# A change to a kernel

A Trainium2 kernel in raw Bass. Each change is traced through the code before it is run; then its result is given, and at the end why.

## The inputs

From the reference program:

~~~python
D_MODEL = 1024
BATCH = 1
SEQ = 256
DEPTH = 2
CHUNK = 64
N_MIXERS = 4
Q_BLOCK = 128
EPS = 1e-6
GMLP_CHUNK = 128
GMLP_WIDTH = 1024
GMLP_GROUPS = 8
GMLP_GROUP_DIM = GMLP_WIDTH // GMLP_GROUPS
DIFF_HEADS = 8
DIFF_HEAD_DIM = 64
DIFF_V_DIM = 2 * DIFF_HEAD_DIM
FOX_HEADS = 16
FOX_HEAD_DIM = 64
RNN_WIDTH = 1280
RNN_BLOCKS = 16
RNN_BLOCK_DIM = RNN_WIDTH // RNN_BLOCKS
RNN_CONV = 4
RGLRU_C = 8.0
D_FF = 2816
FFN_CONV = 3
REL_BUCKETS = 32
REL_MAX_DIST = 128
N_A = (DEPTH - 0 + N_MIXERS - 1) // N_MIXERS
N_B = (DEPTH - 1 + N_MIXERS - 1) // N_MIXERS
N_C = (DEPTH - 2 + N_MIXERS - 1) // N_MIXERS
N_D = (DEPTH - 3 + N_MIXERS - 1) // N_MIXERS
DEPTH_2 = 1
D_MIX = D_MODEL
MLA_HEADS = 8
MLA_NOPE = 64
MLA_ROPE = 32
MLA_V = 64
MLA_Q_RANK = 384
MLA_KV_RANK = 256
ROPE_BASE = 10000.0
MOBA_HEADS = 8
MOBA_HEAD_DIM = 64
MOBA_BLOCK = 256
MOBA_TOPK = 3
FFN_RES = 0.5
NEG_INF = -1e30
D_IN = sum(IN_SPLITS)
D_CAT = MLA_HEADS * MLA_V + MOBA_HEADS * MOBA_HEAD_DIM
def setup_inputs(seed=0):
    out = dict(first_inputs(seed))
    for name, value in second_inputs(seed + 1).items():
        if name != "x":
            out[name + "_2"] = value
    return out
def setup_inputs(seed=0):
    import zlib
    import numpy as np
    out = dict(_drawn_inputs(seed))
    spreads = {}
    factors = {'ffn_conv_b': 4.255,
     'ffn1_norm_2': 8.0,
     'mix_norm_2': 8.0,
     'mla_q_norm_2': 8.0,
     'mla_kv_norm_2': 8.0,
     'ffn2_norm_2': 23.134,
     'final_norm_2': 7.412}
    for name, (base, spread) in spreads.items():
        noise = np.random.default_rng([zlib.crc32(name.encode()), seed]).standard_normal(out[name].shape)
        drawn = base * np.exp(spread * noise) if base else spread * noise
        out[name] = __import__('jax').numpy.asarray(drawn.astype(out[name].dtype))
    for name, factor in factors.items():
        out[name] = (out[name] * factor).astype(out[name].dtype)
    return out
~~~

## The kernel

This version passes the check below. Parts that the changes do not touch are left out, as marked.

~~~python
import math
from contextlib import ExitStack
import concourse.bass as bass
from concourse import mybir
F32 = mybir.dt.float32
F32R = mybir.dt.float32r
I32 = mybir.dt.int32
ALU = mybir.AluOpType
ACT = mybir.ActivationFunctionType
AX_X = mybir.AxisListType.X
P = 128
T = 256
TT = T // P
D = 1024
KT = D // P
FF = 2816
NF = FF // P
W = 1024
RAWS = 5
RING = 8
EPS = 1e-6
NEG = -1.0e30
HEADS = 8
DIFF_D = 64
QD, RD = 96, 32
ROT = 64
Q_RANK, KV_RANK = 384, 256
SC = P + T
LAMBDA_INIT = 0.8 - 0.6 * math.exp(-0.3 * 1)
REL = 384
WARM = 6
GMLP = 0
FFN0 = GMLP + 3 * KT
DIFF = FFN0 + 3 * NF
FFN1 = DIFF + 4 * KT
FFN2 = FFN1 + 3 * NF
MIX = FFN2 + 3 * NF
FFN3 = MIX + 32
PANELS = FFN3 + 3 * NF
STARTS = [GMLP, FFN0, DIFF, FFN1, FFN2, MIX, FFN3, PANELS]
POST = (1, 2, 3, 4)
RESIDUAL = {5: 0.5, 6: 1.0, 7: 0.5}
C_LNG = 0
C_LNB = C_LNG + KT
C_QN = C_LNB + KT
C_KVN = C_QN + Q_RANK // P
C_SUB = C_KVN + KV_RANK // P
C_CONV = C_SUB + 1
N_PAR = C_CONV + 2 * NF * 8
K_ID, K_PERM, K_MASK, K_INV = 0, P, 2 * P, 2 * P + SC
N_CST = K_INV + 1
G_PRE, G_POST = 0, 8
def _ffn_order():
    seq = [("x", q) for q in range(4)]
    for f in range(2, NF):
        seq += [("g", f), ("u", f)]
        if 4 <= f < NF - 1:
            seq.append(("d", f - 4))
    return seq + [("d", f) for f in range(NF - 5, NF)]
FFN_ORDER = _ffn_order()
FFN_AT = {name: i for i, name in enumerate(FFN_ORDER)}
def build_program(nc, io):
    with ExitStack() as ctx:
        def sb(name, shape, dt=F32):
            return ctx.enter_context(nc.sbuf_tensor(name, shape, dt))
        def ps(name, shape):
            return ctx.enter_context(nc.psum_tensor(name, shape, F32))
        def sem(name):
            return ctx.enter_context(nc.semaphore(name))
        raw = sb("raw", [P, RAWS, W])
        WH = sb("w_high", [P, RING, W], F32R)
        WL = sb("w_low", [P, RING, W], F32R)
        h = sb("h", [P, TT, D])
        X2 = sb("x_parts", [P, KT, 2, T], F32R)
        AH = sb("a_high", [P, KT, T], F32R)
        AL = sb("a_low", [P, KT, T], F32R)
        c4h = sb("c4_high", [P, T], F32R)
        c4l = sb("c4_low", [P, T], F32R)
        gP = sb("gain_post", [P, D])
        gN = sb("gain_pre", [P, D])
        big1 = sb("big1", [P, 2048])
        big2 = sb("big2", [P, 2048])
        big3 = sb("big3", [P, HEADS * SC])
        w3 = sb("w3", [P, 3, 2 * 2 * SC])
        qk = sb("qk", [P, 2, 2, T])
        otk = sb("otk", [P, 2, TT, P])
        dist = sb("dist", [P, SC])
        cosk, sink, facq = (sb(n, [P, T]) for n in ("cosk", "sink", "facq"))
        krt, rot = sb("krt", [P, T]), sb("rot", [P, T])
        CRs, rkvs = sb("cr", [P, T]), sb("rkv", [P, T])
        par = sb("par", [P, N_PAR])
        cst = sb("cst", [P, N_CST])
        ones = sb("ones", [P, P])
        diag = sb("diag", [P, 4, P])
        rtc = sb("rtc", [P, 4])
        stdc = sb("stdc", [P, 4])
        eps = sb("eps", [P, 1])
        junk = sb("junk", [P, 40])
        ss1, ss2 = sb("ss1", [P, TT, 2]), sb("ss2", [P, TT, 2])
        bt1, sd1, rs1 = (sb(n, [P, TT]) for n in ("bt1", "sd1", "rs1"))
        bt, sd2, rs2 = (sb(n, [P, TT]) for n in ("bt", "sd2", "rs2"))
        g0 = sb("g0", [P, KT])
        lnst = sb("lnst", [P, TT, 2, 6])
        lnmv = sb("lnmv", [P, TT, 2])
        lnsd = sb("lnsd", [P, TT])
        lnr = sb("lnr", [P, TT])
        nm, sm, rs = (sb(n, [P, 2, 4]) for n in ("nm", "sm", "rs"))
        lamc = sb("lamc", [P, 2])
        ss = sb("ss", [P, TT, HEADS])
        ssd = sb("ssd", [P, TT, HEADS])
        ssr = sb("ssr", [P, TT, HEADS])
        lams = sb("lams", [P, 4])
        subg = sb("subg", [P, 1])
        lamrow = sb("lamrow", [P, 4, DIFF_D])
        posi = sb("posi", [P, T + TT], I32)
        posb = sb("posb", [P, 2, T + TT], I32)
        Y = ps("Y", [P, 4, 512])
        G = ps("G", [P, 4, 512])
        Z, PB = G[:, 2, :], G[:, 3, :]
        ident = cst[:, K_ID:K_ID + P]
        wa, wb, wc = (w3[:, i, :].rearrange("p (a b c) -> p a b c", a=2, b=2) for i in range(3))
        xn = w3[:, 1:3, :].rearrange("p a b -> p (a b)")[:, 0:TT * D].rearrange("p (t d) -> p t d", t=TT)
        posf = w3[:, 0, 0:3 * (T + TT)].rearrange("p (a b) -> p a b", a=3)
        vg = big1[:].rearrange("p (t c) -> p t c", t=TT)
        sg = big1[:].rearrange("p (k t) -> p k t", k=KT)
        u8 = big2[:].rearrange("p (k t) -> p k t", k=KT)
        xT = big2[:].rearrange("p (k t) -> p k t", k=KT)
        sqj = big2[:].rearrange("p (t d) -> p t d", t=TT)
        first2 = big1[:, 0:2 * 512].rearrange("p (t c) -> p t c", t=TT)
        wsT = big3[:, 0:D]
        off = big3[:, D:2 * D].rearrange("p (g t) -> p g t", g=KT)
        bsrow = big3[:, 2 * D:3 * D]
        bias = big3[:].rearrange("p (e c) -> p e c", e=HEADS)
        otok = big2[:].rearrange("p (t e d) -> p t e d", t=TT, e=HEADS)
        mobaV = big1[:, 0:1024].rearrange("p (t c) -> p t c", t=TT)
        mlaV = big1[:, 1024:2048].rearrange("p (t c) -> p t c", t=TT)
        qT = big2[:].rearrange("p (e t) -> p e t", e=HEADS)
        kT = big3[:, 0:2048].rearrange("p (e t) -> p e t", e=HEADS)
        craw = w3[:, 0, 0:5 * T].rearrange("p (k t) -> p k t", k=5)
        csq = w3[:, 1, 0:5 * T].rearrange("p (k t) -> p k t", k=5)
        CR, rkv = CRs[:], rkvs[:]
        relw = otk[:].rearrange("p a b c -> p (a b c)")[0:32, 0:HEADS + REL]
        lamp = otk[:, 1, :, 0:DIFF_D]
        relt = qk[:].rearrange("p a b c -> p (a b c)")[0:HEADS, 0:REL]
        CH = [AH[:, k, :] for k in range(4)] + [c4h[:]]
        CL = [AL[:, k, :] for k in range(4)] + [c4l[:]]
        def tok(t):
            return slice(t * P, (t + 1) * P)
        def half(c):
            return slice(c * 512, (c + 1) * 512)
        def x_half(part, t, c):
            return X2[:, 4 * c:4 * c + 4, part, tok(t)]
        def y_half(t, c):
            return Y[:, 2 * t + c, :].rearrange("p (j q) -> p j q", j=4)
        ld = [sem(f"landed{s}") for s in range(RAWS)]
        hi = sem("high_split")
        lo = sem("low_split")
        used = sem("panels_used")
        x_in = [sem(f"x_in{t}") for t in range(TT)]
        xt_in = [sem(f"xT_in{q}") for q in range(4)]
        g0_in, gn_in, gp_in = sem("gain_first_in"), sem("gain_pre_in"), sem("gain_post_in")
        par_in, cst_in, ws_in, rel_in, pos_in, lam_in, out_sem = (
            sem(n) for n in ("par_in", "cst_in", "ws_in", "rel_in", "pos_in", "lam_in", "out_stored"))
        consts = sem("consts_set")
        x0h, x0l, rs0_r, d0_r, r0_ps, r0_r = (
            sem(n) for n in ("x0_high", "x0_low", "rs0_r", "diag0_r", "spread0", "spread0_r"))
        fx_ps, fx_r, fx_T = sem("first_two_ps"), sem("first_two_r"), sem("first_two_turned")
        ws_masked, rowsum_r, off_r = sem("ws_masked"), sem("rowsum_r"), sem("off_r")
        relt_ps, relt_r, rel_wr, rel_rd, bias_r = (
            sem(n) for n in ("relt_ps", "relt_r", "rel_written", "rel_read", "bias_r"))
        pos_r, ang_r, sin_r, tab_r, dist_r = (sem(n) for n in ("pos_r", "ang_r", "sin_r", "tables_r", "dist_r"))
        lam_s, lam_e = sem("lam_sums"), sem("lam_exp")
        y_done, y_sq, yg_r, yb_r, y_std, h_r = (
            sem(n) for n in ("y_done", "y_squares", "y_gained", "yb_r", "y_std", "h_r"))
        h_sq0, h_sq1, bt_r, h_std, xn_r, xt_r, xh_r, xl_r, out_r = (
            sem(n) for n in ("h_squares0", "h_squares1", "bt_r", "h_std", "xn_r", "x_turned", "xh_r", "xl_r", "out_r"))
        tap2, taps, ac_r, pr, hh, hl = (
            sem(n) for n in ("tap2", "taps_r", "gated", "product", "hid_high", "hid_low"))
        v_ps, vg_r, mv_s, lnsd_r, vhat_r, u_sc, u_r, m_r, vp_r, s_r = (
            sem(n) for n in ("v_first", "vg_r", "mean_var", "lnsd_r", "vhat_r", "u_scaled", "u_r", "mixed_r", "vp_r", "s_r"))
        ah, al = sem("a_high_r"), sem("a_low_r")
        v_r, qk_r, sc_r, nm_r, ex_r, at_r, T_r, pt_r, pv_r, ov_r, ss_r, ot_r = (
            sem(n) for n in ("v_r", "qk_r", "scores_r", "negmax_r", "exp_r", "attn_r", "turned", "turned_r",
                             "pv_r", "ov_r", "ss_r", "out_turned"))
        ssd_r, on_r = sem("ssd_r"), sem("on_r")
        cu_r, csq_r, cms, cstd, cdiag, cbc, ch_r, cl_r, kr_ps, kr_r = (
# ... lines 187 to 190 left out
        scratch = nc.dram_tensor("rel_rows", [HEADS, 16 * REL], F32)
        scratch_ap = scratch.ap()
        block = ctx.enter_context(nc.Block())
        def linker(eng, s):
            n = [0]
            def link(ins):
                n[0] += 1
                ins.then_inc(s, 1)
                eng.wait_ge(s, n[0])
            return link
        Q_DONE = [(qu_ps, 1), (qu_ps, 2), (qu_ps, 3), (used, MIX + 21)]
        K_DONE = [(ku_ps, 1), (used, MIX + 22), (ku_ps, 2), (used, MIX + 23)]
        def seen_turns(a, m):
            return a if a < HEADS else HEADS + 2 * (a - HEADS) + m
        def quarter(b, t, c):
            return 4 * (b - 1) + 2 * t + c + 1
        def eighth(b, t):
            return 2 * (b - 1) + t + 1
# ... lines 209 to 211 left out
            def load(n):
                if n >= RAWS:
                    sp.wait_ge(lo, n - RAWS + 1)
                sp.dma_start(raw[:, n % RAWS, :], panels[n]).then_inc(ld[n % RAWS], 16)
            def gains(b):
                if b > 1:
                    sp.wait_ge(xn_r, 4 * (b - 1))
                sp.dma_start(gN[:], io["gains"][G_PRE + b:G_PRE + b + 1, :].to_broadcast([P, D])).then_inc(gn_in, 16)
                if b in POST:
                    if b > 1:
                        sp.wait_ge(h_r, 4 * (b - 1))
                    sp.dma_start(gP[:], io["gains"][G_POST + b - 1:G_POST + b, :].to_broadcast([P, D]))\
                        .then_inc(gp_in, 16)
            def x_part(q):
                sp.dma_start(xT[:, 2 * q:2 * q + 2, :], io["xT"][:, 2 * q:2 * q + 2, :]).then_inc(xt_in[q], 16)
# ... lines 227 to 246 left out
            def table_rows(a):
                src = bass.AP(scratch, P - 1 - 16 * a, [[REL - 1, 16], [16 * REL, HEADS], [1, T]])
                sp.dma_start(bias[16 * a:16 * a + 16, :, P:SC], src).then_inc(rel_rd, 16)
# ... lines 250 to 267 left out
        def _(pool):
            link = linker(pool, pc)
            g = nc.gpsimd
            g.memset(ones[:], 1.0)
            g.memset(eps[:], EPS).then_inc(consts, 1)
            pool.wait_ge(consts, 1)
# ... lines 274 to 315 left out
        def _(act):
            s = nc.scalar
            made = [0]
            def upto(last):
                for n in range(made[0], min(last, PANELS - 1) + 1):
                    if n >= RING:
                        act.wait_ge(used, n - RING + 1)
                    act.wait_ge(ld[n % RAWS], 16 * (n // RAWS) + 16)
                    s.copy(WH[:, n % RING, :], raw[:, n % RAWS, :]).then_inc(hi, 1)
                    made[0] = n + 1
            loads = [-1]
            def preload(func):
                loads[0] += 1
                s.activation(junk[:, loads[0]:loads[0] + 1], eps[:], func)
            def y_square(b, t, c):
                if c:
                    act.wait_ge(yg_r, quarter(b, t, 0))
                elif t == 0:
                    act.wait_ge(y_done, b)
                else:
                    act.wait_ge(used, STARTS[b])
                s.activation(sqj[:, t, half(c)], Y[:, 2 * t + c, :], ACT.Square,
                             accum_out=ss1[:, t, c:c + 1]).then_inc(y_sq, 1)
            def y_root(b, t):
                act.wait_ge(y_sq, quarter(b, t, 1))
                act.wait_ge(yb_r, eighth(b, t))
                s.activation(sd1[:, t:t + 1], ss1[:, t, 1:2], ACT.Sqrt, bias=bt1[:, t:t + 1], scale=1.0 / D)\
                    .then_inc(y_std, 1)
# ... lines 344 to 355 left out
            def x_high(b, t, c):
                act.wait_ge(xt_r, quarter(b, t, c))
                s.copy(x_half(0, t, c), y_half(t, c)).then_inc(xh_r, 1)
# ... lines 359 to 379 left out
            def first_two(ph, base):
                for t in range(TT):
                    if t == 0:
                        act.wait_ge(fx_ps, ph + 1)
                    else:
                        act.wait_ge(used, base + 4)
                    s.copy(first2[:, t, :], G[:, t, :]).then_inc(fx_r, 1)
                    upto(base + 7 + t)
# ... lines 388 to 392 left out
                def gap(left):
                    todo = min(target, PANELS - 1) + 1 - made[0]
                    upto(made[0] - 1 + -(-todo // left))
# ... lines 396 to 416 left out
            def ffn(ph, base, with_conv):
                upto(base + 4)
                first_two(ph, base)
                for f in range(NF):
                    c0 = C_CONV + (ph * NF + f) * 8
                    hidden(ph, base, f, (lambda c, c0=c0: par[:, c0 + c:c0 + c + 1]) if with_conv else None)
                preload(ACT.Sqrt)
                upto(base + 3 * NF + 2)
# ... lines 425 to 435 left out
            def turned_out(a, m):
                act.wait_ge(T_r, seen_turns(a, m) + 1)
                s.copy(wc[:, a % 2, 1 if a < HEADS else m, :], PB[:, 0:SC]).then_inc(pt_r, 1)
            act.dma_start(g0[:], io["gain_first"]).then_inc(g0_in, 16)
            act.wait_ge(consts, 1)
            def x0_high(q):
                act.wait_ge(xt_in[q], 16)
                for k in (2 * q, 2 * q + 1):
                    s.activation(X2[:, k, 0, :], xT[:, k, :], ACT.Copy, scale=g0[:, k:k + 1]).then_inc(x0h, 1)
# ... lines 445 to 473 left out
            def gate_u(k):
                act.wait_ge(u_sc, k + 1)
                s.activation(u8[:, 2 * k:2 * k + 2, :], u8[:, 2 * k:2 * k + 2, :], ACT.Gelu_apprx_tanh)\
                    .then_inc(u_r, 1)
            def high_s(k):
                act.wait_ge(s_r, k + 1)
                s.copy(AH[:, k, :], sg[:, k, :]).then_inc(ah, 1)
# ... lines 481 to 498 left out
            boundary(1, ACT.Gelu_apprx_tanh)
            ffn(0, FFN0, True)
            act.wait_ge(lam_s, 1)
            preload(ACT.Exp)
# ... lines 503 to 513 left out
            def squares_out(e):
                act.wait_ge(ov_r, e + 1)
                for t in range(TT):
                    last = s.activation(rot[:, t * P:(t + 1) * P], otok[:, t, e, :], ACT.Square,
                                        accum_out=ss[:, t, e:e + 1])
                return last
            def rms_out(first, end, n):
                preload(ACT.Sqrt)
                act.wait_ge(ac, n)
                s.activation(ssd[:, :, first:end], ss[:, :, first:end], ACT.Sqrt, bias=eps[:], scale=1.0 / P)\
                    .then_inc(ssd_r, 1)
            def high_head(e):
                act.wait_ge(ot_r, e + 1)
                s.activation(AH[:, e, :], G[:, e % 2, 0:T], ACT.Copy, scale=subg[:]).then_inc(ah, 1)
# ... lines 528 to 555 left out
            boundary(3, ACT.Gelu_apprx_tanh)
            ffn(1, FFN1, True)
            boundary(4, ACT.Silu)
            ffn(2, FFN2, False)
            B = MIX
# ... lines 561 to 580 left out
            def cast(a):
                act.wait_ge(ot_r, a + 1)
                s.copy(AH[:, a - 4 if a < 12 else a - 12, :], PB[:, 0:T]).then_inc(ah, 1)
            exps(8)
            turned_out(8, 0), turned_out(8, 1)
# ... lines 586 to 620 left out
        def _(dve):
# ... lines 622 to 624 left out
            def upto(last):
                for n in range(made[0], min(last, PANELS - 1) + 1):
                    dve.wait_ge(hi, n + 1)
                    v.tensor_tensor(WL[:, n % RING, :], raw[:, n % RAWS, :], WH[:, n % RING, :].bitcast(F32),
                                    ALU.subtract).then_inc(lo, 1)
                    made[0] = n + 1
            def y_gained(b, t, c):
                if c == 0:
                    dve.wait_ge(y_sq, quarter(b, t, 0))
                elif t == 0:
                    dve.wait_ge(gp_in, 16 * b)
                    dve.wait_ge(y_done, b)
                else:
                    dve.wait_ge(used, STARTS[b])
                v.tensor_tensor(xn[:, t, half(c)], Y[:, 2 * t + c, :], gP[:, half(c)], ALU.mult).then_inc(yg_r, 1)
            def y_half_mean(b, t):
                v.tensor_scalar(bt1[:, t:t + 1], ss1[:, t, 0:1], 1.0 / D, EPS, ALU.mult, ALU.add).then_inc(yb_r, 1)
            def h_add(b, t):
                dve.wait_ge(y_std, eighth(b, t))
                link(v.reciprocal(rs1[:, t:t + 1], sd1[:, t:t + 1]))
                dve.wait_ge(yg_r, quarter(b, t, 1))
                for c in range(2):
                    v.scalar_tensor_tensor(out=h[:, t, half(c)], in0=xn[:, t, half(c)], scalar=rs1[:, t:t + 1],
                                           in1=h[:, t, half(c)], op0=ALU.mult, op1=ALU.add).then_inc(h_r, 1)
            def h_plus_y(b, t):
                if t == 0:
                    dve.wait_ge(y_done, b)
                else:
                    dve.wait_ge(used, STARTS[b])
                for c in range(2):
                    v.scalar_tensor_tensor(out=h[:, t, half(c)], in0=Y[:, 2 * t + c, :], scalar=RESIDUAL[b],
                                           in1=h[:, t, half(c)], op0=ALU.mult, op1=ALU.add).then_inc(h_r, 1)
            def half_mean(b, t):
                dve.wait_ge(h_sq0, 2 * b + t + 1)
                v.tensor_scalar(bt[:, t:t + 1], ss2[:, t, 0:1], 1.0 / D, EPS, ALU.mult, ALU.add).then_inc(bt_r, 1)
            def x_normed(b, t):
                dve.wait_ge(h_std, 2 * b + t + 1)
                link(v.reciprocal(rs2[:, t:t + 1], sd2[:, t:t + 1]))
                if t == 0:
                    dve.wait_ge(gn_in, 16 * b)
                for c in range(2):
                    v.scalar_tensor_tensor(out=xn[:, t, half(c)], in0=h[:, t, half(c)], scalar=rs2[:, t:t + 1],
                                           in1=gN[:, half(c)], op0=ALU.mult, op1=ALU.mult)\
                        .then_inc(xn_r if b < 7 else out_r, 1)
            def x_low(b, t, c):
                dve.wait_ge(xh_r, quarter(b, t, c))
                v.tensor_tensor(x_half(1, t, c), y_half(t, c), x_half(0, t, c).bitcast(F32), ALU.subtract)\
                    .then_inc(xl_r, 1)
# ... lines 673 to 700 left out
            def spread(ap, n):
                return ap.unsqueeze(1).to_broadcast([ap.shape[0], n, ap.shape[1]])
# ... lines 703 to 706 left out
                def gap(left):
                    todo = min(target, PANELS - 1) + 1 - made[0]
                    upto(made[0] - 1 + -(-todo // left))
# ... lines 710 to 733 left out
            def ffn(ph, base, with_conv):
                upto(base + 8)
                for f in range(NF):
                    c0 = C_CONV + (ph * NF + f) * 8
                    hidden(ph, base, f, (lambda c, c0=c0: par[:, c0 + c:c0 + c + 1]) if with_conv else None)
                upto(base + 3 * NF + 2)
            def evac_qk(a, n_used, scale):
                g = a % 2 if a < HEADS else (a - 7) % 2
                dve.wait_ge(used, n_used)
                v.tensor_scalar(qk[:, a % 2, 0, :], G[:, g, 0:T], scale, None, ALU.mult)
                v.tensor_copy(qk[:, a % 2, 1, :], G[:, g, T:2 * T]).then_inc(qk_r, 1)
            def combine(a):
# ... lines 746 to 757 left out
                else:
                    link(v.tensor_tensor(out, src, spread(cst[:, K_MASK:K_MASK + SC], 2), ALU.add))
                v.tensor_reduce(nm[:, b, 0:2], out[:, :, 0:P], AX_X, ALU.max, negate=True)
                v.tensor_reduce(nm[:, b, 2:4], out[:, :, P:SC], AX_X, ALU.max, negate=True).then_inc(nm_r, 1)
            def weigh(a):
                b = a % 2
# ... lines 764 to 778 left out
            def x0_low(q):
                for k in (2 * q, 2 * q + 1):
                    dve.wait_ge(x0h, k + 1)
                    v.scalar_tensor_tensor(out=X2[:, k, 1, :], in0=xT[:, k, :], scalar=g0[:, k:k + 1],
                                           in1=X2[:, k, 0, :].bitcast(F32), op0=ALU.mult, op1=ALU.subtract)\
                        .then_inc(x0l, 1)
# ... lines 785 to 800 left out
            for t in range(TT):
                last = v.tensor_scalar(diag[:, t, :], ident, rs2[:, t:t + 1], None, ALU.mult)
            last.then_inc(rs0_r, 1)
            upto(7)
# ... lines 805 to 837 left out
            U_BANK = (2, 0, 1, 3)
            def scale_u(k):
                dve.wait_ge(used, KT + 2 * k + 2)
                v.tensor_tensor(u8[:, 2 * k:2 * k + 2, :], Y[:, U_BANK[k], :].rearrange("p (m t) -> p m t", m=2),
                                spread(rkvs[:], 2), ALU.mult).then_inc(u_sc, 1)
# ... lines 843 to 848 left out
            def gate(k):
                dve.wait_ge(u_r, k // 2 + 1)
                v.tensor_tensor(sg[:, k, :], sg[:, k, :], u8[:, k, :], ALU.mult).then_inc(s_r, 1)
            def a_low(k):
                dve.wait_ge(ah, k + 1)
                v.tensor_tensor(AL[:, k, :], sg[:, k, :], AH[:, k, :].bitcast(F32), ALU.subtract).then_inc(al, 1)
            def mixed_in(k0, k1):
                for k in range(k0, k1):
                    last = v.scalar_tensor_tensor(
                        out=sg[:, k, :].rearrange("p (n t) -> p n t", n=2),
                        in0=mixed[:, k, :].rearrange("p (n t) -> p n t", n=2),
                        scalar=par[:, C_LNG + k:C_LNG + k + 1], in1=spread(off[:, k, :], 2),
                        op0=ALU.mult, op1=ALU.add)
                last.then_inc(vp_r, 1)
                dve.wait_ge(vp_r, 1 if k1 < KT else 2)
# ... lines 864 to 883 left out
            v.tensor_scalar(subg[:], par[:, C_SUB:C_SUB + 1], 1.0 - LAMBDA_INIT, None, ALU.mult)
            ffn(0, FFN0, True)
            dve.wait_ge(lam_e, 1)
            v.scalar_tensor_tensor(out=lams[:, 0:1], in0=lams[:, 3:4], scalar=-LAMBDA_INIT, in1=lams[:, 2:3],
# ... lines 888 to 891 left out
            def head_values(e):
                dve.wait_ge(pv_r, e + 1)
                for t in range(TT):
                    last = v.tensor_scalar(otok[:, t, e, :], Z[:, T + t * P:T + (t + 1) * P],
                                           rs[:, e % 2, 2 * t:2 * t + 1], None, ALU.mult)
                last.then_inc(ov_r, 1)
            def inverse_rms(first, end, n):
                dve.wait_ge(ssd_r, n)
                link(v.reciprocal(ssr[:, :, first:end], ssd[:, :, first:end]))
            def norm_head(e):
                for t in range(TT):
                    last = v.tensor_scalar(otok[:, t, e, :], otok[:, t, e, :], ssr[:, t, e:e + 1], None, ALU.mult)
                last.then_inc(on_r, 1)
            def low_head(e):
                dve.wait_ge(ah, HEADS + e + 1)
                v.scalar_tensor_tensor(out=AL[:, e, :], in0=G[:, e % 2, 0:T], scalar=subg[:],
                                       in1=AH[:, e, :].bitcast(F32), op0=ALU.mult, op1=ALU.subtract).then_inc(al, 1)
# ... lines 909 to 937 left out
            for e in range(4, HEADS):
                low_head(e)
                upto(DIFF + min(29 + e, 34))
            upto(DIFF + 34)
            boundary(3)
            ffn(1, FFN1, True)
            boundary(4)
            ffn(2, FFN2, False)
            boundary(5)
            upto(MIX + 9)
            B = MIX
            for k in range(3):
                dve.wait_ge(used, B + 4 + 2 * k + 2)
                if k < 2:
                    v.tensor_copy(craw[:, 2 * k:2 * k + 2, :],
                                  G[:, 2 + k, :].rearrange("p (m t) -> p m t", m=2)).then_inc(cu_r, 1)
                    upto(B + 11 + 2 * k)
                else:
                    v.tensor_copy(craw[:, 4, :], Y[:, 0, 0:T])
                    v.tensor_copy(krt[:], Y[:, 0, T:2 * T]).then_inc(cu_r, 1)
            for k in range(5):
                dve.wait_ge(ch_r, k + 1)
                col = (C_QN + k) if k < 3 else (C_KVN + k - 3)
                v.scalar_tensor_tensor(out=CL[k], in0=craw[:, k, :], scalar=par[:, col:col + 1],
                                       in1=CH[k].bitcast(F32), op0=ALU.mult, op1=ALU.subtract).then_inc(cl_r, 1)
            upto(B + 14)
            dve.wait_ge(dist_r, 1)
            evac_qk(8, B + 12, DIFF_D ** -0.5)
            dve.wait_ge(cstd, 1)
            link(v.reciprocal(rtc[:], stdc[:]))
            for t in range(4):
                last = v.tensor_scalar(diag[:, t, :], ident, rtc[:, t:t + 1], None, ALU.mult)
            last.then_inc(cdiag, 1)
            dve.wait_ge(tab_r, 1)
            dve.wait_ge(kr_ps, 1)
            v.tensor_tensor(rot[ROT:P, :], Y[ROT:P, 3, 0:T], sink[ROT:P, :], ALU.mult)
            link(v.tensor_tensor(krt[ROT:P, :], krt[ROT:P, :], cosk[ROT:P, :], ALU.mult))
            v.tensor_tensor(krt[ROT:P, :], krt[ROT:P, :], rot[ROT:P, :], ALU.add).then_inc(kr_r, 1)
            combine(8)
            upto(B + 16)
            evac_qk(9, B + 14, DIFF_D ** -0.5)
            dve.wait_ge(cbc, 1)
            v.tensor_tensor(CR, facq[:], PB[:, 0:T], ALU.mult)
            v.tensor_copy(rkv[0:64, :], PB[0:64, T:2 * T]).then_inc(cb_r, 1)
            dve.wait_ge(cb_r, 1)
            weigh(8)
            upto(B + 17)
            def outs(a):
                dve.wait_ge(pv_r, a + 1)
                dve.wait_ge(at_r, a + 1)
                for m in range(2):
                    for t in range(TT):
                        last = v.tensor_scalar(otk[:, a % 2, t, 64 * m:64 * m + 64],
                                               Z[:, T + t * P + 64 * m:T + t * P + 64 * m + 64],
                                               rs[:, a % 2, 2 * t + m:2 * t + m + 1], None, ALU.mult)
                last.then_inc(ov_r, 1)
            def low_out(a):
                dve.wait_ge(ah, HEADS + a + 1)
                k = a - 4 if a < 12 else a - 12
                v.tensor_tensor(AL[:, k, :], PB[:, 0:T], AH[:, k, :].bitcast(F32), ALU.subtract).then_inc(al, 1)
            def queries(u):
                dve.wait_ge(*Q_DONE[u])
                v.tensor_tensor(qT[:, 2 * u:2 * u + 2, :], G[:, (7 + u) % 2, :].rearrange("p (m t) -> p m t", m=2),
                                spread(CR, 2), ALU.mult).then_inc(qt_r, 1)
            def keys(u):
                dve.wait_ge(*K_DONE[u])
                v.tensor_tensor(kT[0:64, 2 * u:2 * u + 2, :],
                                G[0:64, (11 + u) % 2, :].rearrange("p (m t) -> p m t", m=2),
                                spread(rkv[0:64, :], 2), ALU.mult).then_inc(mk_r, 1)
            combine(9)
            upto(B + 19)
            evac_qk(10, B + 16, DIFF_D ** -0.5)
            outs(8)
            weigh(9)
            combine(10)
            low_out(8)
            upto(B + 21)
            evac_qk(11, B + 18, DIFF_D ** -0.5)
            outs(9)
            weigh(10)
            combine(11)
            low_out(9)
            upto(B + 22)
            queries(0)
            outs(10)
            weigh(11)
            queries(1)
            low_out(10)
            upto(B + 24)
            queries(2)
            outs(11)
            queries(3)
            upto(B + 25)
            keys(0)
            low_out(11)
            keys(1)
            combine(12)
            keys(2)
            keys(3)
            upto(B + 26)
            weigh(12)
            upto(B + 31)
            for a in range(12, 16):
                if a < 15:
                    combine(a + 1)
                if a > 12:
                    low_out(a - 1)
                upto(B + min(20 + a, 34))
                outs(a)
                if a < 15:
                    weigh(a + 1)
            low_out(15)
            upto(B + 35)
            boundary(6)
            ffn(3, FFN3, False)
            boundary(7)
        @block.tensor
        def _(pe):
            mm = nc.tensor.matmul
            def ready(n):
                pe.wait_ge(lo, n + 1)
            def product(out, j, c, w, xh, xl, first, last, skip=False):
                mm(out, WH[:, j, c:c + w], xh, start=first, stop=False, skip_group_check=skip)
                mm(out, WH[:, j, c:c + w], xl, start=False, stop=False, skip_group_check=skip)
                return mm(out, WL[:, j, c:c + w], xh, start=False, stop=last, skip_group_check=skip)
            def tile_out(n, out):
                ready(n)
                for k in range(KT):
                    last = product(out, n % RING, k * P, P, X2[:, k, 0, :], X2[:, k, 1, :], k == 0, k == KT - 1)
                last.then_inc(used, 1)
            def values(b, n, q, out, t):
                ready(n)
                j = n % RING
                for k2 in range(2):
                    k = 2 * q + k2
                    if b:
                        pe.wait_ge(xl_r, quarter(b, t, k // 4))
                    else:
                        pe.wait_ge(x0l, k + 1)
                    hic, loc = WH[:, j, half(k2)], WL[:, j, half(k2)]
                    xh, xl = X2[:, k, 0, tok(t)], X2[:, k, 1, tok(t)]
                    mm(out, xh, hic, start=k == 0, stop=False)
                    mm(out, xh, loc, start=False, stop=False)
                    last = mm(out, xl, hic, start=False, stop=k == KT - 1)
                return last
            def rows(n, slot, t, first, last):
                ready(n)
                j = n % RING
                xh, xl = AH[:, slot, tok(t)], AL[:, slot, tok(t)]
                for x, w, start, stop in ((xh, WH, first, False), (xl, WH, False, False), (xh, WL, False, last)):
                    for c in range(2):
                        end = mm(Y[:, 2 * t + c, :], x, w[:, j, half(c)], start=start, stop=stop)
                if t == 1:
                    end.then_inc(used, 1)
                return end
            def warm(n):
                for _ in range(n):
                    mm(PB[:, 0:P], ones[:], ident, start=True, stop=True)
            def turn_x(b, t, c):
                pe.wait_ge(xn_r, quarter(b, t, c))
                for j in range(4):
                    last = nc.tensor.transpose(Y[:, 2 * t + c, j * P:(j + 1) * P],
                                               xn[:, t, (4 * c + j) * P:(4 * c + j + 1) * P], ident)
                last.then_inc(xt_r, 1)
            def tail(end, slots, before=None):
                before = before or {}
                def part(i, t):
                    if (i, t) in before:
                        before[i, t]()
                    return rows(end - 5 + i, slots[i], t, False, i == 4)
                for i in range(4):
                    part(i, 0)
                part(0, 1)
                part(4, 0).then_inc(y_done, 1)
                for i in range(1, 4):
                    part(i, 1)
                part(4, 1)
            def first_four(b, out, done=None):
                n = STARTS[b]
                turn_x(b, 0, 0), turn_x(b, 0, 1)
                for p in range(4):
                    if p == 3:
                        turn_x(b, 1, 0)
                    last = values(b, n + p, p, out[0], 0)
                if done is not None:
                    last.then_inc(done, 1)
                turn_x(b, 1, 1)
                for p in range(4):
                    last = values(b, n + p, p, out[1], 1)
                    last.then_inc(used, 1)
            def value_panels(b, p0, ts):
                n = STARTS[b]
                for p in range(p0, p0 + 4):
                    for t in ts:
                        last = values(b, n + p, p // 2, G[:, 2 * t + p % 2, :], t)
                        if t == 1:
                            last.then_inc(used, 1)
                return last
            def ffn(ph, base, b):
                def out(f, m):
                    return G[:, (f + 2) % 4, m * T:(m + 1) * T]
                def hidden_seen(f):
                    pe.wait_ge(hl, ph * NF + f + 1)
                def turn_first(t):
                    pe.wait_ge(fx_r, 2 * ph + t + 1)
                    for m in range(2):
                        for f in range(2):
                            j = (2 * m + f) * P
                            last = nc.tensor.transpose(out(f, m)[:, tok(t)], first2[:, t, j:j + P], ident)
                    return last
                warm(WARM)
                first_four(b, [G[:, 0, :], G[:, 1, :]], fx_ps)
                turn_first(0)
                for i, (kind, f) in enumerate(FFN_ORDER[4:-5]):
                    n = base + 4 + i
                    if (kind, f) == ("u", 2):
                        turn_first(1).then_inc(fx_T, 1)
                    if kind == "d":
                        hidden_seen(f)
                        rows(n, f % KT, 0, f == 0, False)
                        rows(n, f % KT, 1, f == 0, False)
                    else:
                        if kind == "g" and f >= 4:
                            pe.wait_ge(taps if ph < 2 else pr, ph * NF + f - 3)
                        elif kind == "g" and f == 3:
                            pe.wait_ge(fx_r, 2 * ph + 2)
                        tile_out(n, out(f, 0 if kind == "g" else 1))
                last = range(NF - 5, NF)
                tail(base + 3 * NF, [f % KT for f in last],
                     {(i, 0): (lambda f=f: hidden_seen(f)) for i, f in enumerate(last)})
            def scores(a):
                b = a % 2
                if a < 12:
                    pe.wait_ge(qk_r, a + 1)
                for m in range(2):
                    if a < 12:
                        out = Y[:, 2 * b + m, :]
                        q, k = qk[64 * m:64 * m + 64, b, 0, :], qk[64 * m:64 * m + 64, b, 1, :]
                    else:
                        out = Y[:, m, :] if a == 12 else G[:, m, :]
                        q, k = qT[:, 2 * (a - 12) + m, :], kT[:, 2 * (a - 12) + m, :]
                    mm(out[:, 0:P], q[:, 0:P], k[:, 0:P], start=True, stop=True)
                    last = mm(out[:, P:SC], q[:, P:T], k[:, :], start=True, stop=True)
                last.then_inc(sc_r, 1)
            def turn(a, m):
                if a < HEADS:
                    pe.wait_ge(at_r, a + 1)
                else:
                    pe.wait_ge(ex_r, a + 1)
                if seen_turns(a, m):
                    pe.wait_ge(pt_r, seen_turns(a, m))
                if a >= 10 and m == 0:
                    pe.wait_ge(al, HEADS + (12 if a == 12 else a - 1))
                src = wc[:, a % 2, 0, :] if a < HEADS else wb[:, a % 2, m, :]
                for c in range(3):
                    last = nc.tensor.transpose(PB[:, c * P:(c + 1) * P], src[:, c * P:(c + 1) * P], ident)
                last.then_inc(T_r, 1)
            def weigh_values(a, m):
                pe.wait_ge(pt_r, seen_turns(a, m) + 1)
                if a and m == 0:
                    pe.wait_ge(ov_r, a)
                if a < HEADS:
                    at, vals, c0, w = wc[:, a % 2, 1, :], vg[:, :, a * P:(a + 1) * P], 0, P
                else:
                    V, e = (mobaV, 2 * (a - 8) + m) if a < 12 else (mlaV, 2 * (a - 12) + m)
                    at, vals, c0, w = wc[:, a % 2, m, :], V[:, :, e * 64:(e + 1) * 64], 64 * m, 64
                mm(Z[:, T + c0:T + c0 + w], at[:, 0:P], vals[:, 0, :], start=True, stop=True)
                mm(Z[:, T + P + c0:T + P + c0 + w], at[:, P:2 * P], vals[:, 0, :], start=True, stop=False)
                last = mm(Z[:, T + P + c0:T + P + c0 + w], at[:, 2 * P:3 * P], vals[:, 1, :], start=False, stop=True)
                if a < HEADS or m == 1:
                    last.then_inc(pv_r, 1)
            pe.wait_ge(consts, 1)
            value_panels(0, 0, (0, 1))
            pe.wait_ge(rel_in, 16)
            mm(Y[0:HEADS, 3, 0:REL], relw[:, 0:HEADS], relw[:, HEADS:HEADS + REL], start=True, stop=True)\
                .then_inc(relt_ps, 1)
            value_panels(0, 4, (0,)).then_inc(v_ps, 1)
            pe.wait_ge(rs0_r, 1)
            for t in range(TT):
                last = mm(Y[:, 2, t * P:(t + 1) * P], ones[:], diag[:, t, :], start=True, stop=True)
            last.then_inc(r0_ps, 1)
            value_panels(0, 4, (1,))
            pe.wait_ge(ws_masked, 1)
            for c in range(2):
                last = mm(Y[:, c, :], ones[:], wsT[:, half(c)], start=True, stop=True)
            last.then_inc(rowsum_r, 1)
            pe.wait_ge(r0_r, 1)
            for k in range(KT):
                if k == 2:
                    pe.wait_ge(off_r, 1)
                if k == 6:
                    pe.wait_ge(vhat_r, 1)
                    for g in range(KT):
                        for n in range(TT):
                            last = mm(G[:, g // 2, (g % 2) * T + n * P:(g % 2) * T + (n + 1) * P],
                                      vg[:, n, g * P:(g + 1) * P], wsT[:, g * P:(g + 1) * P], start=True, stop=True)
                        if g % 2 == 1:
                            last.then_inc(m_r, 1)
                tile_out(GMLP + 8 + k, Y[:, (2, 0, 1, 3)[k // 2], (k % 2) * T:(k % 2 + 1) * T])
            def gated(k):
                pe.wait_ge(al, k + 1)
            pe.wait_ge(u_r, 3)
            for k in range(3):
                gated(k)
                rows(GMLP + 16 + k, k, 0, k == 0, False)
            pe.wait_ge(u_r, 4)
            for k in range(3):
                rows(GMLP + 16 + k, k, 1, k == 0, False)
            tail(FFN0, range(3, KT), {(i, 0): (lambda k=3 + i: gated(k)) for i in range(5)})
            ffn(0, FFN0, 1)
            warm(WARM)
            turn_x(2, 0, 0), turn_x(2, 0, 1)
            for p in range(4):
                if p == 3:
                    turn_x(2, 1, 0)
                values(2, DIFF + p, p // 2, G[:, p % 2, :], 0)
            turn_x(2, 1, 1)
            value_panels(2, 0, (1,))
            value_panels(2, 4, (0,)).then_inc(v_ps, 1)
            value_panels(2, 4, (1,))
            for k in range(HEADS):
                if k >= 2:
                    pe.wait_ge(qk_r, k - 1)
                else:
                    pe.wait_ge(v_r, k + 1)
                for m in range(2):
                    tile_out(DIFF + 8 + 2 * k + m, G[:, k % 2, m * T:(m + 1) * T])
                if k >= 2:
                    turn(k - 2, 0)
                if k == 1:
                    pe.wait_ge(v_r, 4)
                if k >= 1:
                    scores(k - 1)
                if k >= 2:
                    weigh_values(k - 2, 0)
            def head_out(e):
                pe.wait_ge(on_r, e + 1)
                if e >= 2:
                    pe.wait_ge(al, HEADS + e - 1)
                else:
                    pe.wait_ge(qk_r, HEADS)
                for t in range(TT):
                    last = nc.tensor.transpose(G[:, e % 2, t * P:(t + 1) * P], otok[:, t, e, :], ident)
                last.then_inc(ot_r, 1)
            def head_split(e):
                pe.wait_ge(al, HEADS + e + 1)
            def head_rows(e, t):
                head_split(e)
                rows(DIFF + 24 + e, e, t, e == 0, False)
            scores(7)
            head_out(0), head_out(1)
            turn(6, 0)
            pe.wait_ge(nm_r, HEADS - 1)
            head_rows(0, 0)
            weigh_values(6, 0)
            head_out(2)
            head_rows(1, 0)
            head_rows(2, 0)
            turn(7, 0)
            head_out(3)
            pe.wait_ge(nm_r, HEADS)
            head_rows(0, 1)
            weigh_values(7, 0)
            head_rows(1, 1)
            head_rows(2, 1)
            tail(FFN1, range(3, HEADS),
                 {(0, 0): lambda: head_split(3),
                  (1, 0): lambda: (head_out(4), head_out(5), head_split(4)),
                  (2, 0): lambda: (head_out(6), head_split(5)),
                  (3, 0): lambda: (head_out(7), head_split(6)),
                  (4, 0): lambda: head_split(7)})
            ffn(1, FFN1, 3)
            ffn(2, FFN2, 4)
            B = MIX
            warm(WARM)
            first_four(5, [G[:, 0, :], G[:, 1, :]])
            for k in range(6):
                tile_out(B + 4 + k, (G[:, 2, :], G[:, 3, :], Y[:, 0, :])[k // 2][:, (k % 2) * T:(k % 2 + 1) * T])
            def column_sums():
                pe.wait_ge(csq_r, 3)
                for t in range(TT):
                    for c0, ks in ((4, range(3)), (6, range(3, 5))):
                        for k in ks:
                            last = mm(Z[:, c0 + t:c0 + t + 1], csq[:, k, t * P:(t + 1) * P], ones[:, 0:1],
                                      start=k == ks[0], stop=k == ks[-1])
                last.then_inc(cms, 1)
                pe.wait_ge(cu_r, 3)
                mm(Y[:, 3, 0:T], cst[:, K_PERM:K_PERM + P], krt[:], start=True, stop=True).then_inc(kr_ps, 1)
            def column_factors():
                pe.wait_ge(cdiag, 1)
                for t in range(4):
                    last = mm(PB[:, t * P:(t + 1) * P], ones[:], diag[:, t, :], start=True, stop=True)
                last.then_inc(cbc, 1)
            def moba_pair(j):
                if j < 2:
                    pe.wait_ge(v_r, 6 - j)
                else:
                    pe.wait_ge(qk_r, HEADS + j - 1)
                for m in range(2):
                    tile_out(B + 10 + 2 * j + m, G[:, (j + 1) % 2, m * T:(m + 1) * T])
            def mla_q(u):
                if u == 0:
                    pe.wait_ge(cl_r, 5)
                if u < 2:
                    pe.wait_ge(qk_r, 11 + u)
                else:
                    pe.wait_ge(qt_r, u - 1)
                for m in range(2):
                    for k in range(3):
                        blk = 3 * (2 * u + m) + k
                        n = B + 18 + blk // 8
                        if blk % 8 == 0:
                            ready(n)
                        last = product(G[:, (7 + u) % 2, m * T:(m + 1) * T], n % RING, blk % 8 * P, P,
                                       CH[k], CL[k], k == 0, k == 2)
                        if blk % 8 == 7:
                            last.then_inc(used, 1)
                if u < 3:
                    last.then_inc(qu_ps, 1)
            def mla_k(u):
                if u < 2:
                    pe.wait_ge(qt_r, u + 3)
                else:
                    pe.wait_ge(mk_r, u - 1)
                n = B + 21 + u // 2
                if u % 2 == 0:
                    ready(n)
                for m in range(2):
                    for k in range(2):
                        last = product(G[:, (11 + u) % 2, m * T:(m + 1) * T], n % RING,
                                       ((u % 2 * 2 + m) * 2 + k) * P, P, CH[3 + k], CL[3 + k],
                                       k == 0, k == 1)
                last.then_inc(used if u % 2 == 1 else ku_ps, 1)
            def mla_v():
                n = B + 23
                ready(n)
                j = n % RING
                for t in range(TT):
                    pe.wait_ge(mk_r, 3 + t)
                    for k in range(2):
                        xh, xl = CH[3 + k][:, tok(t)], CL[3 + k][:, tok(t)]
                        hic, loc = WH[:, j, half(k)], WL[:, j, half(k)]
                        mm(G[:, 1 - t, :], xh, hic, start=k == 0, stop=False)
                        mm(G[:, 1 - t, :], xh, loc, start=False, stop=False)
                        last = mm(G[:, 1 - t, :], xl, hic, start=False, stop=k == 1)
                last.then_inc(used, 1)
            def pair_out(a):
                pe.wait_ge(ov_r, a + 1)
                if a in (11, 15):
                    pe.wait_ge(al, HEADS + a)
                else:
                    pe.wait_ge(pt_r, seen_turns(a + 1, 1) + 1)
                for t in range(TT):
                    last = nc.tensor.transpose(PB[:, t * P:(t + 1) * P], otk[:, a % 2, t, :], ident)
                last.then_inc(ot_r, 1)
            def out_split(k):
                pe.wait_ge(al, 2 * HEADS + k + 1)
            def out_rows(k):
                out_split(k)
                for t in range(TT):
                    rows(B + 24 + k, (k + 4) % KT, t, k == 0, False)
            moba_pair(0)
            column_sums()
            scores(8)
            moba_pair(1)
            column_factors()
            pe.wait_ge(cb_r, 1)
            turn(8, 0), scores(9), turn(8, 1), weigh_values(8, 0), moba_pair(2), weigh_values(8, 1)
            turn(9, 0), scores(10), turn(9, 1), weigh_values(9, 0), pair_out(8), moba_pair(3), weigh_values(9, 1)
            turn(10, 0), scores(11), turn(10, 1), weigh_values(10, 0), pair_out(9), mla_q(0), weigh_values(10, 1)
            turn(11, 0), mla_q(1), turn(11, 1), weigh_values(11, 0), pair_out(10), mla_q(2), weigh_values(11, 1)
            mla_q(3), mla_k(0), pair_out(11), mla_k(1)
            pe.wait_ge(mk_r, 1)
            pe.wait_ge(kt_rot, 1)
            scores(12)
            mla_k(2), mla_k(3), mla_v()
            pe.wait_ge(nm_r, 13)
            out_rows(0)
            pe.wait_ge(mlav_r, 2)
            for a in range(12, 15):
                turn(a, 0)
                pe.wait_ge(nm_r, a + 1)
                scores(a + 1)
                turn(a, 1)
                weigh_values(a, 0)
                if a > 12:
                    pair_out(a - 1)
                if a < 14:
                    out_rows(a - 11)
                weigh_values(a, 1)
            turn(15, 0), turn(15, 1)
            weigh_values(15, 0)
            pair_out(14)
            weigh_values(15, 1)
            tail(FFN3, [(k + 4) % KT for k in range(3, 8)],
                 {(0, 0): lambda: out_split(3),
                  (1, 0): lambda: out_split(4),
                  (2, 0): lambda: out_split(5),
                  (3, 0): lambda: (pair_out(15), out_split(6)),
                  (4, 0): lambda: out_split(7)})
            ffn(3, FFN3, 6)
def _feature_panels(w):
    k, n = w.shape
    return w.reshape(k // P, P, n // P, P).transpose(2, 1, 0, 3).reshape(n // P, P, k)
def _token_panels(w):
    k, n = w.shape
    return w.reshape(k // 256, 2, P, n // 512, 512).transpose(0, 3, 2, 1, 4).reshape(-1, P, W)
def _row_panels(w):
    return w.reshape(-1, P, W)
def _ffn_panels(gate, up, down):
    import numpy as np
    first = np.concatenate([gate[:, 0:2 * P], up[:, 0:2 * P]], axis=1)
    parts = {"x": _token_panels(first), "g": _feature_panels(gate), "u": _feature_panels(up), "d": _row_panels(down)}
    return np.stack([parts[kind][f] for kind, f in FFN_ORDER])
def _mix_panels(w_in, w_uq, w_ukv, w_out):
    import numpy as np
    c = _feature_panels(w_in[:, 0:Q_RANK + KV_RANK])
    kr = _feature_panels(np.tile(w_in[:, 640:672], (1, 4)))
    mv = _token_panels(w_in[:, 1696:2208])
    mq, mk = _feature_panels(w_in[:, 672:1184]), _feature_panels(w_in[:, 1184:1696])
    pairs = np.stack([mq, mk], axis=1).reshape(8, P, W)
    heads = w_uq.reshape(3, P, HEADS, QD)
    heads = np.concatenate([heads, heads[..., ROT + RD // 2:], heads[..., ROT:ROT + RD // 2]], axis=3)
    uq = heads.transpose(1, 2, 0, 3).reshape(P, 3, W).transpose(1, 0, 2)
    uk = w_ukv.reshape(2, P, 2, 4, P).transpose(2, 1, 3, 0, 4).reshape(2, P, W)
    uv = w_ukv.reshape(2, P, HEADS, 2, 64)[:, :, :, 1].transpose(1, 0, 2, 3).reshape(1, P, W)
    out = _row_panels(w_out)
    return np.concatenate([mv, c, kr, pairs, uq, uk, uv, out[4:], out[:4]])
def _cols(v):
    return v.reshape(-1, P).T
def _buckets():
    import numpy as np
    rel = np.arange(REL) - (T - 1)
    n = np.abs(rel)
    nf = np.maximum(n, 1).astype(np.float32)
    large = 8 + (np.log(nf / np.float32(8)) / np.float32(math.log(16)) * np.float32(8)).astype(np.int32)
    return np.where(rel > 0, 16, 0) + np.where(n < 8, n, np.minimum(large, 15))
# ... lines 1475 to 1490 left out
def kernel(**inputs):
# ... lines 1492 to 1534 left out
    io = {k[3:]: nc.dram_tensor(k, v.shape, mybir.dt.from_np(v.dtype), kind="ExternalInput").ap()
          for k, v in arrays.items()}
    io["out"] = nc.dram_tensor("out_y", (T, D), F32, kind="ExternalOutput").ap()
# ... lines 1538 to 1542 left out
~~~

## The check

Each version is built for the chip and then run in the instruction-level simulator with its race detector on. The run must end, and the outputs must be finite and agree with the reference within bounds. A version can fail by a data race, a semaphore race, a deadlock, NaN or inf, wrong values, a read of memory that it has not written, or a refusal by the build. The simulator fills memory that was never written with NaN and refuses most reads of bytes that still belong to an earlier tile. The race detector takes semaphore waits and drains, with what follows from them, as order. Queue order serves between TensorE's matmuls and transposes, except in the row-tile case below; on another engine it does not order a compute instruction's write after an earlier compute instruction's read, whatever the distance. It also counts as data races, when nothing orders them, two engines on one PSUM bank and 32-partition quadrant, reads included; two matmuls from different row tiles of one tiling mode into one bank and quadrant; and two Pool instructions in which different Q7 cores both read or both write the same 16 partitions, the cores being counted from each operand's start partition. A wait on an engine's compute instruction covers its earlier compute instructions. Most reads of SBUF or PSUM bytes last written under another tensor's name are refused, padding included.

## Change 1, to the kernel above

~~~diff
--- before.py
+++ after.py
@@ -28,7 +28,6 @@
 SC = P + T
 LAMBDA_INIT = 0.8 - 0.6 * math.exp(-0.3 * 1)
 REL = 384
-WARM = 6
 GMLP = 0
 FFN0 = GMLP + 3 * KT
 DIFF = FFN0 + 3 * NF
@@ -1090,9 +1089,6 @@
                 if t == 1:
                     end.then_inc(used, 1)
                 return end
-            def warm(n):
-                for _ in range(n):
-                    mm(PB[:, 0:P], ones[:], ident, start=True, stop=True)
             def turn_x(b, t, c):
                 pe.wait_ge(xn_r, quarter(b, t, c))
                 for j in range(4):
@@ -1145,8 +1141,7 @@
                             j = (2 * m + f) * P
                             last = nc.tensor.transpose(out(f, m)[:, tok(t)], first2[:, t, j:j + P], ident)
                     return last
-                warm(WARM)
-                first_four(b, [G[:, 0, :], G[:, 1, :]], fx_ps)
+                    first_four(b, [G[:, 0, :], G[:, 1, :]], fx_ps)
                 turn_first(0)
                 for i, (kind, f) in enumerate(FFN_ORDER[4:-5]):
                     n = base + 4 + i
@@ -1245,7 +1240,6 @@
                 rows(GMLP + 16 + k, k, 1, k == 0, False)
             tail(FFN0, range(3, KT), {(i, 0): (lambda k=3 + i: gated(k)) for i in range(5)})
             ffn(0, FFN0, 1)
-            warm(WARM)
             turn_x(2, 0, 0), turn_x(2, 0, 1)
             for p in range(4):
                 if p == 3:
@@ -1309,7 +1303,6 @@
             ffn(1, FFN1, 3)
             ffn(2, FFN2, 4)
             B = MIX
-            warm(WARM)
             first_four(5, [G[:, 0, :], G[:, 1, :]])
             for k in range(6):
                 tile_out(B + 4 + k, (G[:, 2, :], G[:, 3, :], Y[:, 0, :])[k // 2][:, (k % 2) * T:(k % 2 + 1) * T])
~~~

### Trace

1. The diff, hunk by hunk.
 - Constant `WARM = 6` is removed.
 - `def warm(n)` is removed from the tensor block; it wrote `PB[:, 0:P]` (G bank 3) and touched no semaphore.
 - In the tensor engine's `ffn`, `warm(WARM)` is removed and `first_four(b, [G[:, 0, :], G[:, 1, :]], fx_ps)` moves from 16 to 20 spaces of indent. It concerns G banks 0 and 1, Y, X2, WH/WL and semaphores `xn_r`, `xt_r`, `xl_r`, `lo`, `fx_ps`, `used`.
 - `warm(WARM)` is removed before `turn_x(2, 0, 0)`.
 - `warm(WARM)` is removed before `first_four(5, ...)`.

2. The removed name. Does any printed call of `warm` or use of `WARM` remain? The tensor block had three calls, in `ffn`, before `turn_x(2, 0, 0)` and before `first_four(5, ...)`; all three go. The tensor block is printed whole, so no name is left dangling there.

3. The removed matmuls. They were `mm(PB[:, 0:P], ones[:], ident, start=True, stop=True)` with no `then_inc`, so no wait counted them. Does a later reader need their data or their written-bits? PB is next written by `tile_out(n, out(f, m))`, whose first product has `start=True` at `k == 0`, or in the mixer by `tile_out(B + 6, G[:, 3, :]...)`, also with `start` at k = 0. In DIFF, the first PB user is `value_panels(2, 0, (1,))` with out `G[:, 2 * t + p % 2, :]`, bank 3 for p = 1, again `start=k == 0`. These three removals close by those flags.

4. The moved call. The lines are now, in order, `def turn_first(t):` at 16 spaces, its body at 20, `return last` at 20, then `first_four(b, ...)` at 20. Does the call belong to `ffn` or to `turn_first`? Its indent equals that of `return last`, so it belongs to `turn_first` and stands after an unconditional return. It is legal Python and never runs. The statement that follows in `ffn` is `turn_first(0)` at 16 spaces.

5. What no longer gets issued, for `ffn(0, FFN0, 1)`: `turn_x(1, t, c)` four times, each with `last.then_inc(xt_r, 1)`; the values of panels FFN0+0..3 into G[:, 0] and G[:, 1]; one `last.then_inc(done, 1)` on `fx_ps`; four `last.then_inc(used, 1)`.

6. PE's first instruction in `ffn` is now from `turn_first(0)`: `pe.wait_ge(fx_r, 2 * ph + t + 1)`, which is fx_r >= 1. Who raises `fx_r`? The ACT `first_two`: `s.copy(first2[:, t, :], G[:, t, :]).then_inc(fx_r, 1)`. For t = 0 it is behind `act.wait_ge(fx_ps, ph + 1)`, so fx_ps >= 1.

7. Who raises `fx_ps`? Only the `done` argument of `first_four`, and the only call that passes it is the dead one; `first_four(5, ...)` passes none. fx_ps stays 0. ACT cannot pass `first_two(0, FFN0)`, so fx_r stays 0, and PE cannot pass `turn_first(0)`. PE waits on ACT and ACT waits on PE.

8. Could ACT stop even earlier? `x_high` waits `act.wait_ge(xt_r, quarter(b, t, c))`, with quarter(1, 0, 0) = 1. xt_r comes only from `turn_x`, and the next printed live one, `turn_x(2, 0, 0)`, stands after `ffn(0, ...)` on PE. The body of `boundary` is left out, so whether ACT stops there or in `first_two` is not settled, but both waits have no live producer. The hang does not depend on it.

9. Could something else fail earlier? The phases before `ffn(0, ...)`, through `tail(FFN0, ...)`, have no changed line. The panel loop also stalls: `act.wait_ge(used, n - RING + 1)` needs the four missing `used` increments, a consequence rather than a separate fault. Wrong values from untouched G banks would need ACT to read them, which it cannot reach. No race is added here either, since PE and ACT stop at their waits before any access that has lost its order.

10. Weighing. One fault is certain on every schedule: the first `ffn` on PE waits for `fx_r` >= 1, while ACT waits for something (`xt_r` or `fx_ps`) that only the unreachable `first_four` would raise. The three `warm` removals are harmless. The forecast is that the run stops in a deadlock at the start of the first FFN.

Verdict before the run: it deadlocks (chance of passing: 1 in 100).

### Result

The version deadlocked.

~~~text
DeadlockException: Deadlock detected!
simulate(): machine quiescent with 54 timeline(s) still parked — deadlock:
  core 0 I-1039: parked on SemWait { wait: SyncWait { sync_type: semaphore, id: 160, ant_name: Some("x_turned"), wait_mode: sem_ge_imm, wait_value: Some(1), wait_reg: None }, receive_overhead_ns: 8 }
  core 0 I-133: parked on SemWait { wait: SyncWait { sync_type: semaphore, id: 106, ant_name: Some("low_split"), wait_mode: sem_ge_imm, wait_value: Some(29), wait_reg: None }, receive_overhead_ns: 0 }
  core 0 I-3139: parked on SemWait { wait: SyncWait { sync_type: semaphore, id: 161, ant_name: Some("xh_r"), wait_mode: sem_ge_imm, wait_value: Some(1), wait_reg: None }, receive_overhead_ns: 7 }
[cut]
~~~

## Trying a fix

Steps 4 to 8 found this fault. The message settles what step 8 left open: one engine is parked on `x_turned` (`xt_r`) at 1, another on `xh_r` at 1, and the loads on `low_split` at 29. Only `turn_x`, reached through the dead `first_four`, would raise `xt_r`. The list is cut.

~~~diff
--- before.py
+++ after.py
@@ -1142,5 +1142,5 @@
                             last = nc.tensor.transpose(out(f, m)[:, tok(t)], first2[:, t, j:j + P], ident)
                     return last
-                    first_four(b, [G[:, 0, :], G[:, 1, :]], fx_ps)
+                first_four(b, [G[:, 0, :], G[:, 1, :]], fx_ps)
                 turn_first(0)
                 for i, (kind, f) in enumerate(FFN_ORDER[4:-5]):
~~~

At 16 spaces the call runs again in each `ffn` before `turn_first(0)`, so `xt_r`, `fx_ps` and four `used` increments return with the counts the other engines expect. The `warm` matmuls stay removed; they raised no semaphore, and later groups in `PB` begin with `start=True`. The risk left is an order that rested on them unnoticed, but removing writes to `PB` adds no conflicting access, so a pass is very likely. Chance of passing: 96 in 100.

The patched version passed the check.

The patched version passed (not run on a chip), which confirms the misplaced call as the fault; the patch cures it. It gives up nothing of the change: all three `warm` calls stay removed. The cause's "Only `turn_x`, reached through the dead `first_four`, would raise `xt_r`" is too narrow: the direct call `turn_x(2, 0, 0)` raises it too, but stands after the stalled `ffn`. No other place needs mending.

## Why change 1 failed

The deciding rule comes from the code: a wait never ends when an increment that it cannot do without is either unreachable or queued behind a wait that depends on it. Before the change the call stood in the body of `ffn`, ahead of `turn_first(0)`, so the producers ran first. A chip would hang too (not run): the Trainium skill's hang page names unsatisfiable semaphore waits as a cause.

The trace in hindsight. The forecast before the run was right. Step 4 decided it, with steps 5 to 8 following the lost increments.

Step 3 is false where it says "PB is next written by `tile_out(n, out(f, m))`": in `ffn`, `turn_first` comes first, and its transposes for f = 1 write `out(1, m)`, which is `G[:, (1 + 2) % 4]` = bank 3, that is PB. The conclusion that nothing needed the warm results stands, and the patched version, which passes without them, supports it for the simulator.

Step 8 rested openly on the left-out body of `boundary`; the parked wait is likely in `x_high(1, 0, 0)`, earlier than the `fx_ps` wait of step 7. Its "both waits have no live producer" is false for `xt_r`, as is step 10's claim that only the unreachable `first_four` would raise it: `turn_x(2, 0, 0)` is live, but queued behind the stalled `ffn(0, ...)`. Step 9 misplaces the panel stall: the 24 `used` increments made before `ffn(0, ...)` let ACT copy panels up to 31, and the wait parked on `xt_r`, which in the printed code only ACT's `x_high` makes, points to ACT having stopped there, before any wait on a missing `used`.

To carry over. When an edit shifts a call's indent, check which function now holds the call and whether it follows a return. Then list every semaphore increment the call made and check that each wait on it still gets its count from a producer that runs and is not queued behind that wait.
